# A change to a kernel

A Trainium2 kernel in raw Bass. Each change is traced through the code before it is run; then its result is given, and at the end why.

## The inputs

From the reference program:

~~~python
D_MODEL = 2048
BATCH = 1
SEQ = 512
DEPTH = 1
CHUNK = 64
N_MIXERS = 2
EPS = 1e-6
SSM_EXPAND = 2
D_INNER = SSM_EXPAND * D_MODEL
SSM_HEADDIM = 64
SSM_HEADS = D_INNER // SSM_HEADDIM
SSM_GROUPS = 8
SSM_HEADS_PER_GROUP = SSM_HEADS // SSM_GROUPS
SSM_STATE = 128
SSM_CONV = 4
SSD_CHUNK = CHUNK
CONV_DIM = D_INNER + 2 * SSM_GROUPS * SSM_STATE
SSM_IN = D_INNER + CONV_DIM + SSM_HEADS
DT_MIN = 1e-3
DT_MAX = 1e-1
POOL_EXPAND = 2
D_POOL = POOL_EXPAND * D_MODEL
POOL_WINDOWS = (2, 4, 8, 16)
POOL_GROUPS = len(POOL_WINDOWS)
POOL_GROUP_DIM = D_POOL // POOL_GROUPS
D_MIX = D_MODEL
D_RNN = D_MIX // 2
RNN_BLOCKS = 16
RNN_BLOCK = D_RNN // RNN_BLOCKS
CONV_WIDTH = 4
LRU_C = 8.0
MLA_HEADS = 8
QK_NOPE = 128
QK_ROPE = 64
V_HEAD = 128
D_ATT = MLA_HEADS * V_HEAD
Q_LORA = 512
KV_LORA = 512
ROPE_THETA = 10000.0
Q_BLOCK = 128
IN_SPLITS = (D_RNN, D_RNN, Q_LORA, KV_LORA, QK_ROPE, D_ATT)
D_IN = D_RNN + D_RNN + Q_LORA + KV_LORA + QK_ROPE + D_ATT
ADA_SCALE = 0.5
def setup_inputs(seed=0):
    out = dict(first_inputs(seed))
    for name, value in second_inputs(seed + 1).items():
        if name != "x":
            out[name + "_2"] = value
    return out
def setup_inputs(seed=0):
    import zlib
    import numpy as np
    out = dict(_drawn_inputs(seed))
    spreads = {}
    factors = {'ssm_conv_b': 5.634,
     'b_ada_2': 5.668,
     'conv_b_2': 8.0,
     'b_rg_a_2': 200.0,
     'b_rg_x_2': 64.0,
     'q_a_norm_2': 8.0,
     'w_uq_2': 3.723,
     'kv_a_norm_2': 8.0,
     'q_norm_nope_2': 8.0,
     'q_norm_rope_2': 8.0,
     'k_norm_nope_2': 8.0,
     'k_norm_rope_2': 8.0,
     'w_rg_a_2': 2.772}
    for name, (base, spread) in spreads.items():
        noise = np.random.default_rng([zlib.crc32(name.encode()), seed]).standard_normal(out[name].shape)
        drawn = base * np.exp(spread * noise) if base else spread * noise
        out[name] = __import__('jax').numpy.asarray(drawn.astype(out[name].dtype))
    for name, factor in factors.items():
        out[name] = (out[name] * factor).astype(out[name].dtype)
    return out
~~~

## The kernel

This version passes the check below. Parts that the changes do not touch are left out, as marked.

~~~python
from contextlib import ExitStack
import numpy as np
import concourse.bass as bass
from concourse import mybir
F32 = mybir.dt.float32
F32R = mybir.dt.float32r
I32 = mybir.dt.int32
ALU = mybir.AluOpType
ACT = mybir.ActivationFunctionType
AX_X = mybir.AxisListType.X
P = 128
SEQ = 512
NT = SEQ // P
D = 2048
KB = D // P
# ... lines 16 to 28 left out
RING = 4
UKT = 4
UCOL = 256
UNIT = UKT * UCOL
UPP = KB // UKT
PANELS = 5
GU = PANELS * UPP
DT_UNITS = KB // UKT
ADA = 3 * D
ADA_COLS = ADA // GROUPS
ROW_CONV_W = (0, 48, 128, 176)
ROW_LN, ROW_QA, ROW_KVA = 96, 112, 116
ROW_NORM = 224
# ... lines 42 to 47 left out
NOPE, ROPE, VH = 128, 64, 128
QH = NOPE + ROPE
PAIRS = ATT_HEADS // 2
LORA_KB = 4
COL_QKV, COL_KR, COL_GA = 2048, 3072, 3136
LRU_C = 8.0
SM_SCALE = float(QH) ** -0.5
SERIES_TO = 0.25
NEG = -1.0e30
TKT, TCOL = 2, 512
# ... lines 58 to 61 left out
OUT_PANELS = D // TCOL
# ... lines 63 to 65 left out
U_RNN = U_OUT1 + OUT_PANELS * OUT1_UPP
# ... lines 67 to 69 left out
U_KR = U_GA + GA_PANELS * UPP
U_PAIR = U_KR + DT_UNITS
# ... lines 72 to 83 left out
        self.eng, self.sem, self.n, self.base = eng, sem, 0, 0
    def done(self, instruction):
        instruction.then_inc(self.sem, 1)
        self.n += 1
    def wait(self, behind=0):
        self.eng.wait_ge(self.sem, self.base + (self.n - behind))
# ... lines 90 to 98 left out
def build_program(nc, x, ln_g, final_g, ssm_w_in, ssm_conv_w, ssm_conv_b, ssm_dt_bias, ssm_a_log, ssm_d,
# ... lines 100 to 103 left out
    with ctx:
        sem_names = {}
        def sem(name):
            assert name not in sem_names
            sem_names[name] = ctx.enter_context(nc.semaphore(name))
            return sem_names[name]
        def sb(name, shape, dt=F32, scope=ctx):
            return scope.enter_context(nc.sbuf_tensor(name, shape, dt))
# ... lines 112 to 114 left out
        ada_part = nc.dram_tensor("ada_part", (P, ADA), F32).ap()
        ps = ctx.enter_context(nc.psum_tensor("ps", [P, 8, 512], F32))
# ... lines 117 to 119 left out
        ident = sb("ident", [P, P])
        ones = sb("ones", [P, P])
        cols = sb("cols", [P, 4 * P])
        ysq = sb("ysq", [P, SEQ])
        small = sb("small", [P, 64])
        yrs, x1ss, x1rs = small[:, 0:4], small[:, 4:8], small[:, 8:12]
        rsq, rskv, krs = small[:, 12:16], small[:, 16:20], small[:, 20:24]
        shc, scc = small[:, 24:40], small[:, 40:56]
# ... lines 128 to 193 left out
        qkvc = sb("qkvc", [P, 2 * LORA_KB, SEQ], F32, scope2)
        scope_f = ExitStack()
        gr = sb("gr", [P, RNN_BLOCKS, SEQ], F32, scope_f)
        h_hi = sb("h_hi", [P, KB, SEQ], F32R, scope_f)
        h_lo = sb("h_lo", [P, KB, SEQ], F32R, scope_f)
# ... lines 199 to 205 left out
        q_tok = sb("q_tok", [P, NT, 2, QH], F32, scope_a)
        kv_tok = sb("kv_tok", [P, NT, 2, NOPE + VH], F32, scope_a)
        sqt = sb("sqt", [P, NT, 2, QH], F32, scope_a)
        prob = sb("prob", [P, 2, SEQ], F32, scope_a)
        pt = sb("pt", [P, NT, SEQ], F32, scope_a)
        qt = sb("qt", [P, 2, SEQ], F32, scope_a)
        kt = sb("kt", [P, 2, SEQ], F32, scope_a)
        qpt = sb("qpt", [P, SEQ], F32, scope_a)
        kpt = sb("kpt", [P, SEQ], F32, scope_a)
        vt = sb("vt", [P, NT, 2, VH], F32, scope_a)
        qpe = sb("qpe", [P, NT, 2, ROPE], F32, scope_a)
# ... lines 217 to 219 left out
        gain_c = sb("gain_c", [P, 2], F32, scope_a)
# ... lines 221 to 227 left out
        y2_lo = sb("y2_lo", [P, KB, SEQ], F32R, scope_z)
        xo = sb("xo", [P, NT, TCOL], F32, scope_z)
        oo = sb("oo", [P, NT, TCOL], F32, scope_z)
        scope_z.close()
        scope2.close()
        scope_e = ExitStack()
        x1t = sb("x1t", [P, NT, D], F32, scope_e)
# ... lines 235 to 242 stand in the diff
        invf = sb("invf", [P, ROPE // 2], F32, scope_e2)
        ra = [ysq[:, i * P:(i + 1) * P].rearrange("p (t n) -> p t n", t=NT) for i in range(3)]
        le = [ysq[:, 3 * P + i * RNN_BLOCKS:3 * P + (i + 1) * RNN_BLOCKS] for i in range(4)]
        scope_e2.close()
# ... lines 247 to 262 left out
        unit_used = sem("unit_used")
        dve_step = sem("dve_step")
# ... lines 265 to 315 left out
        x1g_squared = sem("x1g_squared")
        x1_summed = sem("x1_summed")
# ... lines 318 to 324 stand in the diff
        ada_cols_ready = sem("ada_cols_ready")
        xh_ready = sem("xh_ready")
        h_turned = sem("h_turned")
        h_mod_ready = sem("h_mod_ready")
        h_hi_ready = sem("h_hi_ready")
# ... lines 330 to 347 left out
        mask_ready = sem("mask_ready")
# ... lines 349 to 351 left out
        kr_squared = sem("kr_squared")
        latent_squared = sem("latent_squared")
# ... lines 354 to 359 stand in the diff
        kpe_turned = sem("kpe_turned")
        kpt_ready = sem("kpt_ready")
        q_read = sem("q_read")
        kv_read = sem("kv_read")
# ... lines 364 to 370 left out
        pe_turned = sem("pe_turned")
        qk_ready = sem("qk_ready")
        v_ready = sem("v_ready")
# ... lines 374 to 377 left out
        prob_turned = sem("prob_turned")
        pt_ready = sem("pt_ready")
        head_summed = sem("head_summed")
# ... lines 381 to 387 left out
        z_bank_freed = sem("z_bank_freed")
# ... lines 389 to 409 left out
        def _(sp):
# ... lines 411 to 438 left out
            def body(g, prev, cur):
                if not cur:
                    return
                for u in range(GU):
# ... lines 443 to 458 left out
                    for to, rows_, at, n in loads:
                        sp.dma_start(to, rows_[:, :, bass.ds(at, n)]).then_inc(raw_landed[s], 16)
# ... lines 461 to 470 left out
            def load(unit, slot, view, src):
                sp.wait_ge(lo_ready, unit)
# ... lines 473 to 494 left out
            def load_x1(i):
# ... lines 496 to 501 left out
                sp.dma_start(x1p[:], x_tok[:, :, bass.ds(at, TCOL)]).then_inc(x_in_landed, 16)
# ... lines 503 to 515 left out
            sp.sem_inc(x1_free, 16)
# ... lines 517 to 523 left out
            def load_panel(i, unit, col):
                at = col if isinstance(col, int) else sp.snap(col)
                for u in range(UPP):
                    n = unit + u - RING + 1
                    load(n if isinstance(n, int) else sp.snap(n), u % RING, unit_ap(w_raw, u % RING),
                         w2_rows[:, u * UKT:(u + 1) * UKT, bass.ds(at, UCOL)])
            load_panel(0, U_RNN, 0)
            sp.wait_ge(unit_used, U_RNN - OUT1_UPP // 2)
            sp.wait_ge(x1_free, 16 * OUT_PANELS)
# ... lines 533 to 547 stand in the diff
                load_panel(i, i * UPP + U_RNN, i * UCOL)
            with sp.Fori(0, QKV_PANELS) as i:
                load_panel(i, i * UPP + U_QKV, i * UCOL + COL_QKV)
            with sp.Fori(0, GA_PANELS) as i:
                load_panel(i, i * UPP + U_GA, i * UCOL + COL_GA)
# ... lines 553 to 572 left out
            def out2_rest(i):
# ... lines 574 to 577 left out
                sp.dma_start(xo[:], x1_tok[:, :, bass.ds(at, TCOL)]).then_inc(xo_landed, 16)
                out2_units(i, range(RING, OUT2_UPP))
            out2_units(0, range(RING))
            sp.wait_ge(unit_used, U_OUT2)
            sp.wait_ge(head_read, ATT_HEADS)
            sp.sem_inc(xo_free, 1)
# ... lines 584 to 588 left out
        def _(pool):
# ... lines 590 to 606 left out
            pool.sem_inc(consts_made, 1)
# ... lines 608 to 616 left out
            pool.sem_inc(yt_free, 1)
            def body(g, prev, cur):
# ... lines 619 to 627 left out
                if cur:
                    pool.wait_ge(ada_used, g * KB + KB)
                    pool.dma_start(columns(ada_part, g * ADA_COLS, ADA_COLS), ada_acc[:]).then_inc(ada_stored, 16)
                if prev:
# ... lines 632 to 646 left out
                    pool.sem_inc(yt_free, 1)
            walk(pool, body, st, 2 * GB)
            pool.wait_ge(h_lo_ready, KB)
# ... lines 650 to 652 left out
            pool.sem_inc(gates_free, 1)
# ... lines 654 to 660 left out
            pool.wait_ge(unit_used, U_PAIR)
            pool.wait_ge(rnn_done, RNN_BLOCKS)
            for k, gain in enumerate((q_norm_nope_2, k_norm_nope_2)):
                pool.dma_start(gain_c[:, k:k + 1], gain[0].rearrange("(c o) -> c o", o=1)).then_inc(gains_landed, 16)
# ... lines 665 to 696 left out
        def _(act):
# ... lines 698 to 708 left out
            def hi(g, u):
# ... lines 710 to 714 left out
                else:
                    ahead = u // GU
                    n = u % GU
                    act.wait_ge(raw_landed[s], (g * 7 + 7 * ahead + 1 + 2 + n // RING + n // (3 * UPP)) * 16)
                    act.wait_ge(unit_used, before - RING + 1)
                    n = UNIT
                nc.scalar.activation(w_hi[:, s, 0:n], w_raw[:, s, 0:n], ACT.Copy).then_inc(hi_ready, 1)
            for u in range(DT_UNITS):
                hi(None, u)
            for kb in range(KB):
                act.wait_ge(x_turned, kb + 1)
                nc.scalar.activation(hn_hi[:, kb, :], ps[:, kb % 8, :], ACT.Copy,
                                     scale=cols[:, ROW_LN + kb:ROW_LN + kb + 1]).then_inc(hn_hi_ready, 1)
# ... lines 728 to 736 left out
            def take_raw(g, j):
                act.wait_ge(unit_used, g * GU + (j + 1) * UPP + DT_UNITS)
# ... lines 739 to 751 left out
            def z_tanh(g, j):
                act.wait_ge(unit_used, g * GU + (4 + j) * UPP + DT_UNITS)
# ... lines 754 to 785 left out
            def split_hi(unit, slot, landed):
                act.wait_ge(raw_landed[slot], landed * 16)
                act.wait_ge(unit_used, unit - RING + 1)
                nc.scalar.activation(w_hi[:, slot, :], w_raw[:, slot, :], ACT.Copy).then_inc(hi_ready, 1)
# ... lines 790 to 792 left out
            def y_hi(j):
                for b in (2 * j, 2 * j + 1):
                    if b % 2 == 0:
                        act.wait_ge(y_in_landed[j % 2], 16 * (j // 2 + 1))
                    if b == 0:
                        act.wait_ge(unit_used, U_OUT1)
                    nc.scalar.activation(y_block(b, 0), y_in[:, j % 2, b % 2, :], ACT.Copy,
                                         scale=cols[:, ROW_NORM + b:ROW_NORM + b + 1]).then_inc(y_hi_ready, 1)
# ... lines 801 to 804 left out
            nc.scalar.activation(gz[:], yt[:], ACT.Square).then_inc(y_squared, 1)
# ... lines 806 to 812 left out
            def x1_squares(i):
# ... lines 814 to 822 left out
                act.dma_start(x1_tok[:, :, bass.ds(i * TCOL, TCOL)], x1p[:]).then_inc(x1_free, 16)
# ... lines 824 to 834 left out
                x1_squares(i)
            for n, r in ((1, x1rs), (2, x1rr)):
# ... lines 837 to 852 stand in the diff
            for k in range(2):
                nc.scalar.activation(rope_t[:, k, :, :], ra[1 - k][:], ACT.Sin).then_inc(rope_ready, 1)
            act.wait_ge(h_turned, KB)
            def panels(part, unit, count, dst, lru=None):
                fb = part * 8
                with act.Fori(0, count) as i:
                    for u in range(UPP):
                        if u == UPP - 1:
                            act.wait_ge(f_bank_done, i + (part * 4 + 1))
                            nc.scalar.activation(dst[:, bass.ds(i * 2, 1), :], ps[:, 0:1, :], ACT.Copy
                                                 ).then_inc(f_bank_freed, 1)
                            act.wait_ge(unit_used, i * UPP + (unit + UPP))
                            nc.scalar.activation(dst[:, bass.ds(i * 2 + 1, 1), :], ps[:, 1:2, :], ACT.Copy
                                                 ).then_inc(f_bank_freed, 1)
                            if lru is not None:
                                act.wait_ge(var_ready, i + (lru + 1))
# ... lines 869 to 873 left out
                        if u == 1:
                            act.wait_ge(gates_summed, i + (lru + 1))
# ... lines 876 to 878 left out
                            nc.scalar.activation(lt[3][:], gr[:, bass.ds(j, 1), :].rearrange("p o n -> p (o n)"),
                                                 ACT.Tanh, scale=0.5).then_inc(gates_ready, 1)
                        if u == 2:
                            act.wait_ge(logs_ready, i + (lru + 1))
                            nc.scalar.activation(lt[0][:], lt[1][:], ACT.Exp)
                            nc.scalar.activation(lt[4][:], lt[4][:], ACT.Exp).then_inc(decays_ready, 1)
            panels(0, U_RNN, 4, xr)
            panels(1, U_RNN + 16, 4, gr)
            panels(2, U_QKV, 4, qkvc, 0)
            panels(3, U_GA, 4, ga, 4)
            for u in range(RING):
# ... lines 890 to 919 stand in the diff
                        act.wait_ge(v_ready, g)
                        nc.scalar.activation(gth[:], ga[:, bass.ds(gp * 2, 2), :], ACT.Tanh, scale=0.5
                                             ).then_inc(ga_tanh_ready, 1)
                    if prev:
                        n = (k % 4 + 1) * P
                        act.wait_ge(max_ready, gp * 8 + k + 1)
                        if k >= 2:
                            act.wait_ge(prob_turned, gp * 8 + k - 1)
                        nc.scalar.activation(prob[:, k % 2, 0:n], ps[:, 4 + k % 2, 0:n], ACT.Exp,
                                             bias=sm[:, 1, k:k + 1], scale=SM_SCALE,
                                             accum_out=sm[:, 2, k:k + 1]).then_inc(exp_ready, 1)
                    if cur and k == 2:
                        act.wait_ge(q_read, g + 1)
                        nc.scalar.activation(sqt[:], q_tok[:], ACT.Square).then_inc(sq_ready, 1)
                    if cur and k == 4:
                        act.wait_ge(kv_read, g + 1)
                        act.wait_ge(q_reduced, g + 1)
                        nc.scalar.activation(sqt[:, :, :, 0:NOPE], kv_tok[:, :, :, 0:NOPE], ACT.Square
                                             ).then_inc(sq_ready, 1)
                    if cur and k == 5:
                        act.wait_ge(nrm_ready, g + 1)
                        nc.scalar.activation(nrm[:], nrm[:], ACT.Sqrt).then_inc(nrm_std_ready, 1)
# ... lines 942 to 948 stand in the diff
            with act.Fori(1, PAIRS) as g:
                pair(g, True, True)
            pair(PAIRS, True, False)
            act.wait_ge(head_read, ATT_HEADS)
            act.wait_ge(unit_used, U_OUT2)
            for b in range(KB):
                src = xr[:, b, :] if b < 8 else ga[:, b - 8, :]
                nc.scalar.activation(y2_hi[:, b, :], src, ACT.Copy).then_inc(y2_hi_ready, 1)
            def out2_panel(i, last):
# ... lines 958 to 962 left out
                act.dma_start(out_tok[:, :, bass.ds(i * TCOL, TCOL)], oo[:]).then_inc(out_stored, 16)
# ... lines 964 to 968 left out
        def _(dve):
# ... lines 970 to 997 left out
            def lo(g, u):
                s = u % RING
                n = UKT * HEADS if g is None else UNIT
                dve.wait_ge(hi_ready, u + 1 if g is None else g * GU + u + DT_UNITS + 1)
# ... lines 1002 to 1006 left out
            dve.wait_ge(unit_used, DT_UNITS)
# ... lines 1008 to 1054 left out
            def ada_rows(g, k):
                dve.wait_ge(ada_landed[k % 2], (g * (KB // 2) + k // 2 + 1) * 16)
# ... lines 1057 to 1062 left out
                dve.wait_ge(ada_used, g * KB + k)
                ins = nc.vector.scalar_tensor_tensor(ada_acc[:], ada_raw[:, k % 2, :], silu_c[:, k:k + 1],
                                                     ada_acc[:], ALU.mult, ALU.add)
                ins.then_inc(ada_used, 1)
# ... lines 1067 to 1095 left out
            def chunk_prepare(gp, c):
# ... lines 1097 to 1102 left out
                for r in range(HPG):
                    ins = nc.vector.tensor_scalar(seg[:, r, :], csb[:, s, r, :], cs[:, r:r + 1], 0.0,
# ... lines 1105 to 1139 left out
            def chunk_skip(gp, c):
# ... lines 1141 to 1143 left out
                for b in range(GB):
                    ins = nc.vector.scalar_tensor_tensor(
# ... lines 1146 to 1194 left out
            def split_lo(unit, slot):
                dve.wait_ge(hi_ready, unit + 1)
                nc.vector.tensor_tensor(w_lo[:, slot, :], w_raw[:, slot, :], w_hi[:, slot, :].bitcast(F32),
                                        ALU.subtract).then_inc(lo_ready, 1)
# ... lines 1199 to 1222 left out
            def x1_panel(i):
                dve.wait_ge(x_in_landed, i * 16 + 16)
                for t in range(NT):
                    if t < NT - 1:
                        dve.wait_ge(d_bank_done, i * (NT - 1) + t + 1)
                    else:
                        dve.wait_ge(unit_used, i * OUT1_UPP + (U_OUT1 + OUT1_UPP))
# ... lines 1230 to 1232 left out
                    dve.sem_inc(d_bank_freed, 1)
# ... lines 1234 to 1240 left out
            def x1_sum(i):
                dve.wait_ge(x1g_squared, i * NT + NT)
                for k, s_ in enumerate((x1ss, x1gs)):
                    part = x1_part[:, k, :]
                    if isinstance(i, int):
                        ins = nc.vector.tensor_copy(s_, part)
                    else:
                        ins = nc.vector.tensor_tensor(s_, s_, part, ALU.add)
                ins.then_inc(x1_summed, 1)
# ... lines 1250 to 1264 left out
            mean_eps(x1rs, x1ss, D).then_inc(x1_mean_ready, 1)
# ... lines 1266 to 1272 left out
            mean_eps(x1rr, x1rr, D).then_inc(x1_mean_ready, 1)
# ... lines 1274 to 1285 left out
            dve.wait_ge(ada_reduced, 2)
            nc.vector.tensor_tensor(shc, ps[:, 4, 0:KB], cols[:, ROW_SHIFT_B:ROW_SHIFT_B + KB], ALU.add)
            nc.vector.scalar_tensor_tensor(scc, ps[:, 5, 0:KB], 1.0, cols[:, ROW_SCALE_B:ROW_SCALE_B + KB],
                                           ALU.add, ALU.add).then_inc(ada_cols_ready, 1)
# ... lines 1290 to 1297 stand in the diff
            for j in range(D // 512):
                at = slice(j * 512, (j + 1) * 512)
                ins = nc.vector.tensor_tensor(gateb[:, at], gateb[:, at], ps[:, j, :], ALU.add)
            st.done(ins)
            st.wait()
            dve.sem_inc(f_bank_freed, 2)
# ... lines 1304 to 1355 left out
            def panels(unit, count, lru=None):
                with dve.Fori(0, count) as i:
                    if lru is not None:
                        st.enter(i + 1, LRU_STEPS)
                        j = i + lru
                        n = i + (lru + 1)
                        xb = xr[:, bass.ds(j, 1), :].rearrange("p o n -> p (o n)")
                        gb = gr[:, bass.ds(j, 1), :].rearrange("p o n -> p (o n)")
# ... lines 1364 to 1373 stand in the diff
            def lru_conv(xb, j):
                st.done(nc.vector.tensor_copy(lc[:], lconst[:, :, bass.ds(j, 1)].rearrange("p k o -> p (k o)")))
                st.wait()
                st.done(nc.vector.tensor_scalar(lt[0][:], xb, lc[:, 3:4], lc[:, 4:5], ALU.mult, ALU.add))
                for k in (2, 1, 0):
                    off = TAPS - 1 - k
                    st.wait()
                    ins = nc.vector.scalar_tensor_tensor(lt[0][:, off:], xb[:, 0:SEQ - off], lc[:, k:k + 1],
# ... lines 1382 to 1384 left out
                ins.then_inc(xc_ready, 1)
# ... lines 1386 to 1419 left out
            dve.wait_ge(unit_used, U_PAIR)
            nc.vector.tensor_copy(kpt[0:ROPE, :], ps[0:ROPE, 0, :]).then_inc(kr_taken, 1)
            for b in range(2 * LORA_KB):
                dve.wait_ge(c_hi_ready, b + 1)
                at = ROW_QA + b
                nc.vector.scalar_tensor_tensor(c_lo[:, b, :], qkvc[:, b, :], cols[:, at:at + 1],
                                               c_hi[:, b, :].bitcast(F32), ALU.mult, ALU.subtract
                                               ).then_inc(c_lo_ready, 1)
# ... lines 1428 to 1434 left out
            dve.wait_ge(latent_summed, 2)
            st.done(mean_eps(small[:, 12:20], ps[:, 4, 0:8], 4 * P))
# ... lines 1437 to 1444 stand in the diff
                if len(shape) == 3:
                    temps = [a[:, :, 0, :] for a in rt]
# ... lines 1447 to 1461 left out
            st.wait()
            st.done(nc.vector.tensor_tensor(kr_tok[:], kr_tok[:],
# ... lines 1464 to 1480 stand in the diff
                        st.done(nc.vector.tensor_reduce(sm[:, 0, k:k + 1], ps[:, 4 + k % 2, 0:n], AX_X, ALU.max))
                        st.wait()
                        nc.vector.tensor_scalar(sm[:, 1, k:k + 1], sm[:, 0, k:k + 1], -SM_SCALE, None, ALU.mult
                                                ).then_inc(max_ready, 1)
                    if prev and 1 <= k < 9:
# ... lines 1486 to 1488 left out
                        st.done(nc.vector.reciprocal(sm[:, 3, j:j + 1], sm[:, 2, j:j + 1]))
                        st.wait()
                        nc.vector.tensor_scalar(prob[:, j % 2, 0:n], prob[:, j % 2, 0:n], sm[:, 3, j:j + 1], None,
# ... lines 1492 to 1506 stand in the diff
                        nc.vector.tensor_reduce(nrm[:, 1, :, :], sqt[:, :, :, NOPE:], AX_X, ALU.add
                                                ).then_inc(q_reduced, 1)
# ... lines 1509 to 1516 left out
                    if cur and k == 6:
                        dve.wait_ge(nrm_std_ready, g + 1)
                        nc.vector.reciprocal(nrm[:], nrm[:]).then_inc(nope_normed, 1)
                        dve.wait_ge(nope_normed, g * 2 + 1)
                        for k_, a in ((0, q_tok), (2, kv_tok)):
                            v_ = a[:, :, :, 0:NOPE].rearrange("p t h n -> p (t h) n")
                            ins = nc.vector.tensor_tensor(
                                v_, v_, nrm[:, k_, :, :].rearrange("p t h -> p (t h)").unsqueeze(2).broadcast_to(
                                    [P, 2 * NT, NOPE]), ALU.mult)
                        ins.then_inc(nope_normed, 1)
                if prev:
                    head_out(gp, 1)
                if cur:
                    dve.wait_ge(kv_read, g + 1)
                    nc.vector.tensor_copy(vt[:], kv_tok[:, :, :, NOPE:]).then_inc(v_ready, 1)
            def head_out(gp, h):
                dve.wait_ge(head_summed, gp * 2 + h + 1)
                nc.vector.scalar_tensor_tensor(ga[:, bass.ds(gp * 2 + h, 1), :].rearrange("p o n -> p (o n)"),
# ... lines 1535 to 1551 stand in the diff
                for u in range(OUT2_UPP):
                    if u == OUT2_UPP - 1:
                        dve.wait_ge(xo_landed, i * 16 + 16)
                        dve.wait_ge(out_stored, i * 16 + 16)
                        for t in range(NT):
                            if t < NT - 1:
                                dve.wait_ge(z_bank_done, i * (NT - 1) + t + 1)
                            else:
                                dve.wait_ge(unit_used, i * OUT2_UPP + (U_OUT2 + OUT2_UPP))
                            nc.vector.tensor_tensor(oo[:, t, :], ps[:, t, :], gateb[:, bass.ds(i * TCOL, TCOL)],
                                                    ALU.mult).then_inc(z_bank_freed, 1)
                        dve.wait_ge(z_bank_freed, i * NT + 2 * NT)
                        for t in range(NT):
                            ins = nc.vector.scalar_tensor_tensor(oo[:, t, :], xo[:, t, :], x1rs[:, t:t + 1],
                                                                 oo[:, t, :], ALU.mult, ALU.add)
                        ins.then_inc(o_ready, 1)
                        dve.wait_ge(o_ready, i + 1)
                        dve.sem_inc(xo_free, 1)
# ... lines 1570 to 1575 left out
        def _(pe):
# ... lines 1577 to 1598 left out
            for u in range(DT_UNITS):
                pe.wait_ge(lo_ready, u + 1)
                if u == 0:
                    pe.wait_ge(hn_lo_ready, KB)
# ... lines 1603 to 1606 left out
                mm.then_inc(unit_used, 1)
# ... lines 1608 to 1623 left out
            def project(g, u):
# ... lines 1625 to 1639 left out
                mm.then_inc(unit_used, 1)
# ... lines 1641 to 1687 left out
            def tok_unit(unit_wait, slot, n, lhs, kb0, first, last, freed=None, done=None):
# ... lines 1689 to 1699 left out
                mm.then_inc(unit_used, 1)
# ... lines 1701 to 1709 left out
            for u in range(Y_HALF // TKT, OUT1_UPP):
                if u == Y_HALF // TKT + 1:
                    pe.wait_ge(yt_free, GROUPS)
                    pe.wait_ge(y_squared, 1)
                    for t in range(NT):
                        at = slice(t * P, (t + 1) * P)
                        for k in range(GB + 1):
                            mm = nc.tensor.matmul(ps[:, 4, t:t + 1], gz[:, k, at] if k < GB else ysq[:, at],
                                                  ones[:, 0:1], start=k == 0, stop=k == GB)
                    mm.then_inc(ysq_summed, 1)
                out1_unit(0, u)
            with pe.Fori(1, OUT_PANELS) as i:
# ... lines 1722 to 1736 stand in the diff
            for kb in range(KB):
                pe.wait_ge(xh_ready, (kb // 4 + 1) * NT)
                if kb >= 4:
                    pe.wait_ge(h_mod_ready, kb - 3)
                for t in range(NT):
                    mm = nc.tensor.transpose(ps[:, 4 + kb % 4, t * P:(t + 1) * P], xh[:, t, kb * P:(kb + 1) * P],
                                             ident[:])
                mm.then_inc(h_turned, 1)
            def panels(part, unit, count, lru=None):
                with pe.Fori(0, count) as i:
                    for u in range(UPP):
                        pe.wait_ge(lo_ready, i * UPP + (unit + u + 1))
                        if part == 0:
                            pe.wait_ge(h_lo_ready, (u + 1) * UKT)
                        for n in range(2):
                            if u == 0:
                                pe.wait_ge(f_bank_freed, i * 2 + (part * 8 + n + 1))
# ... lines 1754 to 1760 left out
                        mm.then_inc(unit_used, 1)
                        if lru is not None and u == 1:
                            j = i + (lru + 1)
                            pe.wait_ge(xc_ready, j)
                            pe.wait_ge(wblk_landed, i * 64 + (lru + 1) * 64)
# ... lines 1766 to 1774 left out
            for u in range(DT_UNITS):
                pe.wait_ge(lo_ready, U_KR + u + 1)
                for k in range(UKT):
                    kb = u * UKT + k
                    w = [unit_ap(r, u, ROPE)[:, k, :] for r in (w_hi, w_lo)]
                    mm = three(ps[0:ROPE, 0, :], *w, h_hi[:, kb, :], h_lo[:, kb, :], kb == 0, kb == KB - 1)
                mm.then_inc(unit_used, 1)
            pe.wait_ge(kr_taken, 1)
            for t in range(NT):
# ... lines 1784 to 1805 stand in the diff
                at = slice(qb * P, n)
                out_ = ps[:, 4 + k % 2, 0:n]
                if k >= 2:
                    pe.wait_ge(exp_ready, gp * 8 + k - 1)
                nc.tensor.matmul(out_, qt[:, h, at], kt[:, h, 0:n], start=True, stop=False)
                rows = slice(h * ROPE, (h + 1) * ROPE)
                nc.tensor.matmul(out_, qpt[rows, at], kpt[rows, 0:n], start=False, stop=False)
                nc.tensor.matmul(ps[:, 4 + k % 2, qb * P:n], ident[:], maskn[:], start=False, stop=True
                                 ).then_inc(scored, 1)
            def turn_prob(gp, j):
                qb = j % 4
                pe.wait_ge(prob_ready, gp * 8 + j + 1)
                if j:
                    pe.wait_ge(pt_ready, gp * 8 + j)
# ... lines 1820 to 1822 left out
                mm.then_inc(prob_turned, 1)
            def head_sum(gp, h):
                pe.wait_ge(pt_ready, gp * 8 + 4 * h + 4)
                if h:
                    pe.wait_ge(head_read, gp * 2 + 1)
                for kb in range(NT):
                    mm = nc.tensor.matmul(ps[:, 7, kb * P:], vt[:, kb, h, :], pt[:, kb, kb * P:],
                                          start=kb == 0, stop=kb == NT - 1)
# ... lines 1831 to 1839 stand in the diff
                        if k == 2:
                            pe.wait_ge(q_read, g + 1)
                        if k < 2:
                            tok_unit(g * 4 + (U_PAIR + k + 1), k, 2 * QH, blocks((c_hi, c_lo)), half * TKT, half == 0, half == 1)
# ... lines 1844 to 1852 stand in the diff
                if cur:
                    pe.wait_ge(nope_normed, g * 2 + 2)
                    for h in range(2):
                        for t in range(NT):
                            at = slice(t * P, (t + 1) * P)
                            nc.tensor.transpose(ps[:, h, at], q_tok[:, t, h, 0:NOPE], ident[:])
# ... lines 1859 to 1862 left out
                if cur:
                    pe.wait_ge(rope_turned, g + 1)
                    if prev:
                        pe.wait_ge(exp_ready, g * 8)
                    for t in range(NT):
                        mm = nc.tensor.transpose(ps[:, 4, t * P:(t + 1) * P],
# ... lines 1869 to 1874 stand in the diff
            with pe.Fori(0, OUT_PANELS) as i:
                for u in range(OUT2_UPP):
                    pe.wait_ge(y2_lo_ready, (u + 1) * TKT)
                    tok_unit(i * OUT2_UPP + (U_OUT2 + u + 1), u % RING, TCOL, blocks((y2_hi, y2_lo)), u * TKT,
                             u == 0, u == OUT2_UPP - 1,
                             lambda t: pe.wait_ge(z_bank_freed, i * NT + t + 1), z_bank_done)
# ... lines 1881 to 1897 left out
~~~

## The check

Each version is built for the chip and then run in the instruction-level simulator with its race detector on. The run must end, and the outputs must be finite and agree with the reference within bounds. A version can fail by a data race, a semaphore race, a deadlock, NaN or inf, wrong values, a read of memory that it has not written, or a refusal by the build. The simulator fills memory that was never written with NaN and refuses most reads of bytes that still belong to an earlier tile.

## Change 1, to the kernel above

~~~diff
--- before.py
+++ after.py
@@ -235,8 +235,9 @@
         xh = sb("xh", [P, NT, D], F32, scope_e)
         scope_e.close()
         scope_e2 = ExitStack()
-        sb("under_e2", [P, 2 * NT * D + 2 * KB * SEQ], F32, scope_e2)
-        adab = sb("adab", [P, D], F32, scope_e2)
+        sb("under_ada", [P, 2 * NT * D + 2 * KB * SEQ - ADA], F32, scope_e2)
+        ada_in = sb("ada_in", [P, ADA], F32, scope_e2)
+        h_mod = sb("h_mod", [P, 4, SEQ], F32, scope_e2)
         sb("under_x1p", [P, NT * TCOL], F32, scope_e2)
         rt_i = sb("rt_i", [P, NT], I32, scope_e2)
         rt_f = sb("rt_f", [P, NT], F32, scope_e2)
@@ -318,7 +319,7 @@
         x1_mean_ready = sem("x1_mean_ready")
         x1_std_ready = sem("x1_std_ready")
         x1t_landed = sem("x1t_landed")
-        adab_landed = sem("adab_landed")
+        ada_in_landed = sem("ada_in_landed")
         gateb_landed = sem("gateb_landed")
         rope_in_landed = sem("rope_in_landed")
         ada_reduced = sem("ada_reduced")
@@ -354,6 +355,7 @@
         latent_summed = sem("latent_summed")
         latent_var_ready = sem("latent_var_ready")
         latent_std_ready = sem("latent_std_ready")
+        latent_rms_ready = sem("latent_rms_ready")
         c_hi_ready = sem("c_hi_ready")
         c_lo_ready = sem("c_lo_ready")
         kpe_ready = sem("kpe_ready")
@@ -533,15 +535,14 @@
             for t in range(NT):
                 sp.dma_start(x1t[:, t, 0:D - TCOL], x1_rows[t * P:(t + 1) * P, 0:D - TCOL]
                              ).then_inc(x1t_landed, 16)
-            sp.wait_ge(unit_used, U_RNN)
+            sp.wait_ge(unit_used, U_RNN - 2)
             sp.wait_ge(ada_stored, 16 * GROUPS)
-            sp.dma_start(adab[:], ada_part[:, 0:D]).then_inc(adab_landed, 16)
+            for k in range(3):
+                sp.dma_start(ada_in[:, k * D:(k + 1) * D], ada_part[:, k * D:(k + 1) * D]
+                             ).then_inc(ada_in_landed, 16)
             sp.dma_start(rt_i[:], positions_2[0].rearrange("(t p) -> p t", p=P),
                          allow_slow_non_contiguous=True).then_inc(rope_in_landed, 16)
             sp.dma_start(invf[:], inv_freq.partition_broadcast(P)).then_inc(rope_in_landed, 16)
-            for k in (1, 2):
-                sp.wait_ge(ada_reduced, k)
-                sp.dma_start(adab[:], ada_part[:, k * D:(k + 1) * D]).then_inc(adab_landed, 16)
             sp.wait_ge(x1g_ready, NT * OUT_PANELS)
             sp.dma_start(gateb[:], b_ada_2[0, 2 * D:].partition_broadcast(P)).then_inc(gateb_landed, 16)
             with sp.Fori(1, RNN_PANELS) as i:
@@ -837,16 +838,14 @@
                 act.wait_ge(x1_mean_ready, n)
                 nc.scalar.activation(r, r, ACT.Sqrt).then_inc(x1_std_ready, 1)
             act.wait_ge(ada_cols_ready, 1)
-            act.wait_ge(ada_reduced, 3)
             for kb in range(KB):
                 act.wait_ge(h_turned, kb + 1)
                 if kb >= 4:
                     act.wait_ge(h_lo_ready, kb - 3)
-                at = slice(kb % 4 * SEQ, (kb % 4 + 1) * SEQ)
-                nc.scalar.activation(adab[:, at], ps[:, 4 + kb % 4, :], ACT.Identity, bias=shc[:, kb:kb + 1],
+                nc.scalar.activation(h_mod[:, kb % 4, :], ps[:, 4 + kb % 4, :], ACT.Identity, bias=shc[:, kb:kb + 1],
                                      scale=scc[:, kb:kb + 1]).then_inc(h_mod_ready, 1)
                 act.wait_ge(h_mod_ready, kb + 1)
-                nc.scalar.activation(h_hi[:, kb, :], adab[:, at], ACT.Copy).then_inc(h_hi_ready, 1)
+                nc.scalar.activation(h_hi[:, kb, :], h_mod[:, kb % 4, :], ACT.Copy).then_inc(h_hi_ready, 1)
             act.wait_ge(lru_abs_ready, 1)
             nc.scalar.activation(le[1][:], le[1][:], ACT.Exp, scale=-1.0).then_inc(lru_exp_ready, 1)
             act.wait_ge(angles_ready, 1)
@@ -890,30 +889,28 @@
                 split_hi(U_PAIR + u, u, landed_before(U_PAIR) + 1)
             act.wait_ge(rnn_done, RNN_BLOCKS)
             act.wait_ge(unit_used, U_PAIR)
-            for part in range(2):
-                if part:
-                    act.wait_ge(latent_summed, 1)
-                nc.scalar.activation(pt[:], qkvc[:, part * 4:part * 4 + 4, :], ACT.Square
-                                     ).then_inc(latent_squared, 1)
             for b in range(2 * LORA_KB):
                 at = ROW_QA + b
                 nc.scalar.activation(c_hi[:, b, :], qkvc[:, b, :], ACT.Copy, scale=cols[:, at:at + 1]
                                      ).then_inc(c_hi_ready, 1)
+            for part, to in enumerate((pt[:], kv_tok[:].rearrange("p t h n -> p t (h n)"))):
+                nc.scalar.activation(to, qkvc[:, part * 4:part * 4 + 4, :], ACT.Square).then_inc(latent_squared, 1)
             act.wait_ge(kr_ready, 1)
             nc.scalar.activation(sqt[:, :, 0, 0:ROPE], kr_tok[:], ACT.Square).then_inc(kr_squared, 1)
             act.wait_ge(latent_var_ready, 1)
             nc.scalar.activation(small[:, 12:24], small[:, 12:24], ACT.Sqrt).then_inc(latent_std_ready, 1)
             act.wait_ge(gains_landed, 64)
+            act.wait_ge(latent_rms_ready, 1)
             def pair(g, prev, cur):
                 gp = g - 1
                 for k in range(8):
-                    if cur and k in (2, 4):
-                        to, n, r = (q_tok, 2 * QH, rsq) if k == 2 else (kv_tok, TCOL, rskv)
-                        act.wait_ge(unit_used, g * 4 + (U_PAIR + k))
+                    if cur and k in (1, 3):
+                        to, n, r = (q_tok, 2 * QH, rsq) if k == 1 else (kv_tok, TCOL, rskv)
+                        act.wait_ge(unit_used, g * 4 + (U_PAIR + k + 1))
                         for t in range(NT):
                             ins = nc.scalar.activation(to[:, t, :, :].rearrange("p h n -> p (h n)"), ps[:, t, 0:n],
                                                        ACT.Copy, scale=r[:, t:t + 1])
-                        ins.then_inc(q_read if k == 2 else kv_read, 1)
+                        ins.then_inc(q_read if k == 1 else kv_read, 1)
                     if cur and k < 4:
                         split_hi(g * 4 + (U_PAIR + RING + k), k, g + (landed_before(U_PAIR) + 2))
                     if prev and k == 0:
@@ -942,7 +939,7 @@
                 if cur:
                     act.wait_ge(pair_turned, g + 1)
                     nc.scalar.activation(qt[:], ps[:, 0:2, :], ACT.Copy, scale=gain_c[:, 0:1])
-                    nc.scalar.activation(kt[:], ps[:, 2:4, :], ACT.Copy, scale=gain_c[:, 1:2])
+                    nc.scalar.activation(kt[:], ps[:, 2:4, :], ACT.Copy, scale=gain_c[:, 1:2]).then_inc(qk_ready, 1)
                     act.wait_ge(pe_turned, g + 2)
                     nc.scalar.activation(qpt[:], ps[:, 4, :], ACT.Copy).then_inc(qk_ready, 1)
             pair(0, False, True)
@@ -1290,8 +1287,9 @@
             dve.wait_ge(x1_free, 16 * (OUT_PANELS + 1))
             for kb in range(KB):
                 dve.wait_ge(h_hi_ready, kb + 1)
-                at = slice(kb % 4 * SEQ, (kb % 4 + 1) * SEQ)
-                nc.vector.tensor_tensor(h_lo[:, kb, :], adab[:, at], h_hi[:, kb, :].bitcast(F32),
+                if kb == 4:
+                    dve.wait_ge(ada_reduced, 3)
+                nc.vector.tensor_tensor(h_lo[:, kb, :], h_mod[:, kb % 4, :], h_hi[:, kb, :].bitcast(F32),
                                         ALU.subtract).then_inc(h_lo_ready, 1)
             dve.wait_ge(ada_reduced, 3)
             dve.wait_ge(gateb_landed, 32)
@@ -1364,10 +1362,10 @@
                     for u in range(UPP):
                         if lru is not None and u == 3:
                             lru_tail(xb, gb, n)
-                        split_lo(i * UPP + (unit + RING + u), u)
                         if lru is not None and u == 0:
                             lru_conv(xb, j)
-                        if lru is not None and u == 2:
+                        split_lo(i * UPP + (unit + RING + u), u)
+                        if lru is not None and u == 1:
                             lru_logs(gb, n)
                 if lru is not None:
                     st.leave(count, LRU_STEPS)
@@ -1437,8 +1435,8 @@
             st.wait()
             dve.sem_inc(latent_var_ready, 1)
             dve.wait_ge(latent_std_ready, 1)
-            st.done(nc.vector.reciprocal(small[:, 12:24], small[:, 12:24]))
-            st.wait()
+            nc.vector.reciprocal(small[:, 12:24], small[:, 12:24]).then_inc(latent_rms_ready, 1)
+            dve.wait_ge(latent_rms_ready, 1)
             def rotate(dst, src, shape):
                 cos, sin = (rope_t[:, k, :, :] for k in range(2))
                 temps = [a[:] for a in rt]
@@ -1464,17 +1462,24 @@
                                             gain_b[:, ROPE:].unsqueeze(1).broadcast_to([P, NT, ROPE]), ALU.mult))
             st.wait()
             rotate([qpe[:, :, 0, :], qpe[:, :, 1, :]], kr_tok[:], [P, NT, ROPE // 2]).then_inc(kpe_ready, 1)
-            dve.wait_ge(kpe_turned, 1)
-            nc.vector.tensor_copy(kpt[:], ps[:, 5, :]).then_inc(kpt_ready, 1)
             def pair(g, prev, cur):
                 gp = g - 1
                 for k in range(11):
                     if cur and k < 4:
                         split_lo(g * 4 + (U_PAIR + RING + k), k)
-                    if prev and k == 1:
+                    if prev and k == 4:
                         dve.wait_ge(ga_tanh_ready, g)
                         st.done(nc.vector.scalar_tensor_tensor(gth[:], gth[:], 1.0, ga[:, bass.ds(gp * 2, 2), :],
                                                                ALU.add, ALU.mult))
+                    if prev and k >= 3:
+                        j = k - 3
+                        qb = j % 4
+                        if j == NT:
+                            dve.wait_ge(head_summed, gp * 2 + 1)
+                        dve.wait_ge(prob_turned, gp * 8 + j + 1)
+                        nc.vector.tensor_copy(pt[:, 0:qb + 1, qb * P:(qb + 1) * P],
+                                              ps[:, 6, 0:(qb + 1) * P].rearrange("p (k q) -> p k q", q=P)
+                                              ).then_inc(pt_ready, 1)
                     if prev and k < 8:
                         n = (k % 4 + 1) * P
                         dve.wait_ge(scored, gp * 8 + k + 1)
@@ -1492,15 +1497,6 @@
                                                 ALU.mult).then_inc(prob_ready, 1)
                     if prev and k == 8:
                         head_out(gp, 0)
-                    if prev and k >= 3:
-                        j = k - 3
-                        qb = j % 4
-                        if j == NT:
-                            dve.wait_ge(head_summed, gp * 2 + 1)
-                        dve.wait_ge(prob_turned, gp * 8 + j + 1)
-                        nc.vector.tensor_copy(pt[:, 0:qb + 1, qb * P:(qb + 1) * P],
-                                              ps[:, 6, 0:(qb + 1) * P].rearrange("p (k q) -> p k q", q=P)
-                                              ).then_inc(pt_ready, 1)
                     if cur and k == 4:
                         dve.wait_ge(sq_ready, g * 2 + 1)
                         st.done(nc.vector.tensor_reduce(nrm[:, 0, :, :], sqt[:, :, :, 0:NOPE], AX_X, ALU.add))
@@ -1535,17 +1531,19 @@
                                                ps[:, 7, :], 0.5, gth[:, h, :], ALU.mult, ALU.mult
                                                ).then_inc(head_read, 1)
             pair(0, False, True)
+            dve.wait_ge(kpe_turned, 1)
+            nc.vector.tensor_copy(kpt[:], ps[:, 5, :]).then_inc(kpt_ready, 1)
             with dve.Fori(1, PAIRS) as g:
                 st.enter(g, PAIR_STEPS)
                 pair(g, True, True)
             st.leave(PAIRS - 1, PAIR_STEPS)
             pair(PAIRS, True, False)
+            dve.sem_inc(z_bank_freed, NT)
             for b in range(KB):
                 src = xr[:, b, :] if b < 8 else ga[:, b - 8, :]
                 dve.wait_ge(y2_hi_ready, b + 1)
                 nc.vector.tensor_tensor(y2_lo[:, b, :], src, y2_hi[:, b, :].bitcast(F32), ALU.subtract
                                         ).then_inc(y2_lo_ready, 1)
-            dve.sem_inc(z_bank_freed, NT)
             dve.wait_ge(y2_lo_ready, KB)
             dve.sem_inc(out_stored, 16)
             def out2_panel(i, last):
@@ -1722,15 +1720,17 @@
                 for u in range(OUT1_UPP):
                     out1_unit(i, u)
             for k in range(3):
-                pe.wait_ge(adab_landed, 16 * (k + 1))
+                if k == 0:
+                    pe.wait_ge(ada_in_landed, 16 * 3)
                 if k < 2:
                     for b in range(KB):
-                        mm = nc.tensor.matmul(ps[:, 4 + k, b:b + 1], adab[:, b * P:(b + 1) * P], ones[:, 0:1],
+                        mm = nc.tensor.matmul(ps[:, 4 + k, b:b + 1], ada_in[:, k * D + b * P:k * D + (b + 1) * P],
+                                              ones[:, 0:1],
                                               start=True, stop=True)
                 else:
                     pe.wait_ge(d_bank_freed, NT * (OUT_PANELS + 1))
                     for j in range(D // 512):
-                        mm = nc.tensor.matmul(ps[:, j, :], ones[:], adab[:, j * 512:(j + 1) * 512],
+                        mm = nc.tensor.matmul(ps[:, j, :], ones[:], ada_in[:, 2 * D + j * 512:2 * D + (j + 1) * 512],
                                               start=True, stop=True)
                 mm.then_inc(ada_reduced, 1)
             pe.wait_ge(ada_cols_ready, 1)
@@ -1784,22 +1784,23 @@
                 mm = nc.tensor.transpose(ps[:, 6, t * ROPE:(t + 1) * ROPE], kpt[0:ROPE, t * P:(t + 1) * P],
                                          ident[0:ROPE, 0:ROPE])
             mm.then_inc(kr_turned, 1)
-            for part in range(2):
-                pe.wait_ge(latent_squared, part + 1)
+            pe.wait_ge(c_lo_ready, 2 * LORA_KB)
+            def sum_latents():
+                for part, sq in enumerate((pt[:], kv_tok[:].rearrange("p t h n -> p t (h n)"))):
+                    pe.wait_ge(latent_squared, part + 1)
+                    for t in range(NT):
+                        for b in range(LORA_KB):
+                            mm = nc.tensor.matmul(ps[:, 4, part * NT + t:part * NT + t + 1],
+                                                  sq[:, b, t * P:(t + 1) * P], ones[:, 0:1],
+                                                  start=b == 0, stop=b == LORA_KB - 1)
+                    mm.then_inc(latent_summed, 1)
+            def turn_kpe():
+                pe.wait_ge(kpe_ready, 1)
                 for t in range(NT):
-                    for b in range(LORA_KB):
-                        mm = nc.tensor.matmul(ps[:, 4, part * NT + t:part * NT + t + 1], pt[:, b, t * P:(t + 1) * P],
-                                              ones[:, 0:1], start=b == 0, stop=b == LORA_KB - 1)
-                mm.then_inc(latent_summed, 1)
-            pe.wait_ge(kpe_ready, 1)
-            for t in range(NT):
-                mm = nc.tensor.transpose(ps[:, 5, t * P:(t + 1) * P], qpe[:, t, :, :].rearrange("p h n -> p (h n)"),
-                                         ident[:])
-            mm.then_inc(kpe_turned, 1)
-            pe.sem_inc(pe_turned, 1)
-            pe.wait_ge(kpt_ready, 1)
-            pe.wait_ge(c_lo_ready, 2 * LORA_KB)
-            pe.wait_ge(mask_ready, 1)
+                    mm = nc.tensor.transpose(ps[:, 5, t * P:(t + 1) * P],
+                                             qpe[:, t, :, :].rearrange("p h n -> p (h n)"), ident[:])
+                mm.then_inc(kpe_turned, 1)
+                pe.sem_inc(pe_turned, 1)
             def score(gp, k):
                 h, qb = divmod(k, NT)
                 n = (qb + 1) * P
@@ -1831,9 +1832,8 @@
                 mm.then_inc(head_summed, 1)
             def pair(g, prev, cur):
                 gp = g - 1
-                if prev:
-                    pe.wait_ge(qk_ready, g)
-                    pe.wait_ge(v_ready, g)
+                if prev and cur:
+                    pe.wait_ge(qk_ready, 2 * g - 1)
                 for k in range(10):
                     if cur and k < 4:
                         half = k % 2
@@ -1844,9 +1844,16 @@
                         else:
                             tok_unit(g * 4 + (U_PAIR + k + 1), k, TCOL, blocks((c_hi, c_lo)), LORA_KB + half * TKT,
                                      half == 0, half == 1)
+                    if not prev and k == 0:
+                        sum_latents()
+                    if not prev and k == 3:
+                        turn_kpe()
+                    if prev and k == 0:
+                        pe.wait_ge(qk_ready, 2 * g)
+                        pe.wait_ge(v_ready, g)
                     if prev and k < 8:
                         score(gp, k)
-                    if prev and k == 7:
+                    if prev and k == 6:
                         head_sum(gp, 0)
                     if prev and k >= 2:
                         turn_prob(gp, k - 2)
@@ -1869,6 +1876,8 @@
                                                  qpe[:, t, :, :].rearrange("p h n -> p (h n)"), ident[:])
                     mm.then_inc(pe_turned, 1)
             pair(0, False, True)
+            pe.wait_ge(kpt_ready, 1)
+            pe.wait_ge(mask_ready, 1)
             with pe.Fori(1, PAIRS) as g:
                 pair(g, True, True)
             pair(PAIRS, True, False)
~~~

### Trace

**Step 1. Hunks in order.**
- Allocation: `adab` goes. `ada_in` [P, 6144] and `h_mod` [P, 4, 512] come in over a smaller filler.
- Semaphores: `ada_in_landed` replaces `adab_landed`; `latent_rms_ready` is new.
- SP: wait `U_RNN - 2`, three loads at once.
- ACT: `h_mod` used; `ada_reduced` wait dropped; `c_hi` before squares; second squares into `kv_tok`; wait on `latent_rms_ready`; q/kv reads at k = 1, 3; `kt` copy increments `qk_ready`.
- DVE: `ada_reduced` wait at kb 4; `lru_conv` before `split_lo`, `lru_logs` at u 1; reciprocal's semaphore; `kpt` copy after `pair(0)`; gate step at k 4; `pt` copy earlier; `z_bank_freed` credit earlier.
- PE: `ada_in` operands; `sum_latents` and `turn_kpe` inside `pair(0)`; `qk_ready` waits doubled; `head_sum(gp, 0)` at k 6; `kpt_ready` and `mask_ready` after `pair(0)`.

**Step 2. Where does `ada_in` lie?** The old filler is 16384 + 16384 = 32768 words. The new one is 26624, plus 6144 = 32768, so `h_mod` (2048 words) stands exactly where `adab` stood and nothing grows. If `h_lo` (8192 words) ends at 32768, `ada_in` covers its blocks 4 to 15. The new `if kb == 4: dve.wait_ge(ada_reduced, 3)` fits that exactly. `h_lo` 0 to 3 may be written earlier.

**Step 3. Is `U_RNN - 2` early enough?** Two out1 units of `TKT` = 2 blocks remain, so blocks 28 to 31 are still read. Four low blocks are 2048 words, the size of the old `adab` place, which waited for `U_RNN`. That agrees with `y_lo` ending at 34816, before `x1p`, and `ada_in` stopping short of block 28. The layout of `y_block` is left out, so this is consistent but not proven. `h_mod` itself is first written after `h_turned`, which PE increments after all out1 units. `rt_i` and `invf` lie beyond `x1p`.

**Step 4. `ada_in` on PE and the `h_mod` ring.** `pe.wait_ge(ada_in_landed, 16 * 3)` needs all three loads in full, which suits a shared DMA semaphore. Slices `k * D + b * P` stay within 6144. `h_mod[kb % 4]` is rewritten after `h_lo_ready, kb - 3`: kb 4 waits for 1, the subtraction that read slot 0. DVE at kb 4 waits for PE sums issued before `ada_cols_ready` completes nothing further than k = 1; the k = 2 sums wait only on `d_bank_freed`, set earlier. No cycle.

**Step 5. LRU order.** `lru_conv` reads `xr`, written by ACT in `panels(0)`. DVE's splits through `panels(1)` have already waited on later ACT `hi_ready` values, so moving it before the u 0 split loses nothing for `xr`. `lru_logs` at u 1 needs the gates, which PE makes at u 1 from `xc_ready`; PE's u 1 unit was split one panel earlier. ACT's u 2 step waits on `logs_ready` afterwards. The step count per trip is unchanged.

**Step 6. Squares in `kv_tok`.** [P, 4, 2, 256] flattens to [P, 4, 512], the shape of four `qkvc` blocks. The write follows `rnn_done` and `unit_used, U_PAIR`, as for `pt`. ACT overwrites `kv_tok` at k 3 after `unit_used` U_PAIR + 4, and PE issues that unit after `sum_latents`, with matmuls completing in program order. Bank 4 receives complete groups one after another, while the open groups of `tok_unit` are in banks 0 to 3. `latent_rms_ready` gives ACT the finished `rsq` and `rskv`.

**Step 7. Pair loop, g = 1, gp = 0.** `pair(0)` leaves `qk_ready` at 2; PE starts at 1 (`kt` read, so banks 0 to 3 free) and needs 2 before `score(0)` overwrites bank 4. In the last pair g = 4 the wait is 8. ACT k 1 needs U_PAIR + 6, PE k 1 of this pair. PE k 2 needs `q_read` 2, already issued by ACT at k 1. ACT k 3 needs PE's fourth unit, which precedes PE's score(3). At k 6, `head_sum(0)` needs `pt_ready` 4: DVE's copy j = 3 at k 6, now first in that trip, needs `prob_turned` 4 from PE k 5. DVE k 5 needs `scored` 6, also PE k 5. No cycle. Copy j = 4 waits for `head_summed` 1. The gate step at k 4 precedes `head_out` at k 8 and a `st.wait()` follows it.

**Step 8. `turn_kpe` and `qpe`.** Formerly DVE did `dve.wait_ge(kpe_turned, 1)` before `pair(0)`, so everything depending on DVE's pair steps came after the transposes that read `qpe`. Now that wait stands after `pair(0)`, and the transposes come after PE's fourth unit. In `pair(0)` `qpe` must be rewritten with the rotated queries, because PE transposes it at the pair's end after `rope_turned, 1`. What orders this write after `turn_kpe`?

The visible chain is `kv_read`, `nrm_ready`, `nope_normed`; it starts from `unit_used` U_PAIR + 4, incremented by the unit before `turn_kpe`. It does not cover the transposes. PE waits for `kpt_ready` only after the pair.

The remaining edge is `pe.sem_inc(pe_turned, 1)`. The writer's own wait is left out; `act.wait_ge(pe_turned, g + 2)` suggests it waits for `pe_turned` at g + 1. But this increment is not attached to a transpose. The Trainium skill's PSUM page says a sequencer-only increment can fire when earlier instructions are merely dispatched, and that a trailing one is no completion signal. In other places the code puts a wait before such an increment, as in `st.wait()` then `dve.sem_inc(latent_var_ready, 1)`. Here none stands between `mm.then_inc(kpe_turned, 1)` and the `sem_inc`. So the read of `qpe` by PE and its rewrite in `pair(0)` have no printed completion edge.

**Step 9. Remaining credit.** `dve.sem_inc(z_bank_freed, NT)` moved before the `y2_lo` loop. Banks 0 to 3 were last read by ACT's `qt` and `kt` copies, which PE has waited for. This is harmless.

**Step 10. Weighing.** Waits, counts and shapes agree elsewhere, and no deadlock appears. The one lost ordering is on `qpe`: removing the `kpe_turned` wait before `pair(0)` leaves only a sequencer increment. The DMA into `ada_in` is a lesser doubt, with fitting sizes. The forecast is a reported data race on `qpe`, with a pass still possible if the unseen writer waits on something stronger.

Verdict before the run: it fails with a data race (chance of passing: 44 in 100).

### Result

The version passed the check.

## Why change 1 passed

A near version failed with a data race:

~~~text
RaceCondition: Single-core race (core 0)
READ(small) without proper synchronization with prior op WRITE(small) which is DVE instruction #1803, but this READ is only synchronized with DVE instructions through #1802.
Prior Instruction I-4130 : DVE Reciprocal wait:S[latent_std_ready]>=1 out=[dt.float32@small_set+12:[[64, 128], [1, 12]]] in=[dt.float32@small_set+12:[[64, 128], [1, 12]]]  update:S[dve_step]++1
Current Instruction I-2250 : ACT Activation wait:S[unit_used]>=298 out=[dt.float32@q_tok_set:[[1536, 128], [1, 384]]] in=[dt.float32@ps_set:[[4096, 128], [1, 384]], 0, dt.float32@small_set+12:[[64, 128], [1, 1]], 0] func=ActivationFunctionType.Copy 
~~~

From that version to this one:

~~~diff
--- before.py
+++ after.py
@@ -356,4 +356,5 @@
         latent_var_ready = sem("latent_var_ready")
         latent_std_ready = sem("latent_std_ready")
+        latent_rms_ready = sem("latent_rms_ready")
         c_hi_ready = sem("c_hi_ready")
         c_lo_ready = sem("c_lo_ready")
@@ -900,4 +901,5 @@
             nc.scalar.activation(small[:, 12:24], small[:, 12:24], ACT.Sqrt).then_inc(latent_std_ready, 1)
             act.wait_ge(gains_landed, 64)
+            act.wait_ge(latent_rms_ready, 1)
             def pair(g, prev, cur):
                 gp = g - 1
@@ -1434,6 +1436,6 @@
             dve.sem_inc(latent_var_ready, 1)
             dve.wait_ge(latent_std_ready, 1)
-            st.done(nc.vector.reciprocal(small[:, 12:24], small[:, 12:24]))
-            st.wait()
+            nc.vector.reciprocal(small[:, 12:24], small[:, 12:24]).then_inc(latent_rms_ready, 1)
+            dve.wait_ge(latent_rms_ready, 1)
             def rotate(dst, src, shape):
                 cos, sin = (rope_t[:, k, :, :] for k in range(2))
~~~

The riskiest place is ACT's first q read in `pair(0)`. It scales by `rsq`, which DVE's `reciprocal` finishes, and its own wait is only `unit_used` at `U_PAIR + 2`.

In the kernel before the change that wait was enough: PE passed `pe.wait_ge(kpe_ready, 1)` before its first pair unit, and DVE reaches `kpe_ready` only after the reciprocal's `st.wait()`. The change moves that wait into `turn_kpe`, after the fourth unit, so `unit_used` says nothing about the reciprocal any more.

The near version shows the result. I-2250, the ACT Copy into `q_tok` waiting for `unit_used` >= 298, reads `small_set+12`, while I-4130, the DVE Reciprocal, updates only `dve_step`. In this version the reciprocal increments `latent_rms_ready`, and `act.wait_ge(latent_rms_ready, 1)` stands before every `pair` read of `rsq` and `rskv`. `dve.wait_ge(latent_rms_ready, 1)` keeps DVE's own later reads ordered in place of `st.wait()`.

The rule comes from the message and the code: a wait orders a read after a write only if the awaited increments lie behind that write.

The trace in hindsight. Steps 8 and 10 went wrong as a forecast. Step 8 saw that the `kpe_turned` wait had left the front of `pair(0)`, but followed it only to `qpe`. There it treated `pe.sem_inc(pe_turned, 1)` as the likely sole edge, though it noted that the writer's wait is left out. Step 10 then ranked this incomplete chain as "the one lost ordering" and a reported race. The simulator reported none. Which edge it accepted is not printed, and the pass does not settle the skill page's warning about a trailing sequencer increment on a chip. The passing version still has these lines.

Step 6 named the right line, "`latent_rms_ready` gives ACT the finished `rsq` and `rskv`", but did not ask what had ordered that read before. Moving `pe.wait_ge(kpe_ready, 1)` behind the fourth unit breaks the path through `unit_used`, and the printed diff shows this. That makes the new semaphore the deciding line.

To carry over. When a wait on one engine moves later, list the other engines' reads that were ordered only through that engine's subsequent increments, and find a new edge for each. Here ACT's read of `rsq` depended on PE having waited for `kpe_ready` before its pair units.
